# A change to a kernel

A Trainium2 kernel in raw Bass for eight cores. Each change is traced through the code before it is run; then its result is given, and at the end why.

## The inputs

From the reference program:

~~~python
D_MODEL = 1024
BATCH = 8
SEQ = 2048
DEPTH = 1
HEAD_DIM = 64
ATTN_GROUPS = ((128, 1), (512, 4), (2048, 16))
HEADS_PER_GROUP = 8
N_HEADS = HEADS_PER_GROUP * len(ATTN_GROUPS)
ATTN_WIDTH = N_HEADS * HEAD_DIM
ATTN_OUT = HEADS_PER_GROUP * HEAD_DIM
POOL_WINDOWS = (2, 4, 8, 16)
POOL_WIDTH = D_MODEL // 2
POOL_GROUP = POOL_WIDTH // len(POOL_WINDOWS)
D_FF = ((8 * D_MODEL // 3 + 255) // 256) * 256
ROPE_THETA = 10000.0
RMS_EPS = 1e-6
Q_BLOCK = 64
NEG_INF = -1e30
IN_SPLITS = (POOL_WIDTH, ATTN_WIDTH, ATTN_WIDTH, ATTN_WIDTH, D_MODEL, D_MODEL)
IN_WIDTH = sum(IN_SPLITS)
kernel_name = "hybrid_pool_dilated_attn_gated_encoder"
def setup_inputs(seed: int = 0) -> dict:
    key = jax.random.key(seed)
    ks = jax.random.split(key, 16)
    f32 = jnp.float32
    def w(k, shape, fan_in):
        return jax.random.normal(k, shape, f32) * (fan_in ** -0.5)
    def gain(k):
        return 1.0 + 0.05 * jax.random.normal(k, (DEPTH, D_MODEL), f32)
    return {
        "x": jax.random.normal(ks[0], (BATCH, SEQ, D_MODEL), f32),
        "norm_mix_pre": gain(ks[1]),
        "w_in": w(ks[2], (DEPTH, D_MODEL, IN_WIDTH), D_MODEL),
        "w_pool_grp": w(ks[3], (DEPTH, len(POOL_WINDOWS), POOL_GROUP, POOL_GROUP), POOL_GROUP),
        "pool_scale": 1.0 + 0.1 * jax.random.normal(ks[4], (DEPTH, POOL_WIDTH), f32),
        "w_pool_br": w(ks[5], (DEPTH, POOL_WIDTH, D_MODEL), POOL_WIDTH),
        "w_attn_br": w(ks[6], (DEPTH, ATTN_OUT, D_MODEL), ATTN_OUT),
        "w_out": w(ks[7], (DEPTH, D_MODEL, D_MODEL), D_MODEL),
        "norm_mix_post": gain(ks[8]),
        "norm_ffn_pre": gain(ks[9]),
        "w_ffn_gate": w(ks[10], (DEPTH, D_MODEL, D_FF), D_MODEL),
        "w_ffn_up": w(ks[11], (DEPTH, D_MODEL, D_FF), D_MODEL),
        "w_ffn_down": w(ks[12], (DEPTH, D_FF, D_MODEL), D_FF),
        "norm_ffn_post": gain(ks[13]),
    }
~~~

## The kernel

This version passes the check below. Parts that the changes do not touch are left out, as marked.

~~~python
import numpy as np
from collections import defaultdict
from contextlib import ExitStack
import concourse.bass as bass
import concourse.mybir as mybir
from concourse.bass_utils import run_bass_kernel_spmd
F32 = mybir.dt.float32
BF16 = mybir.dt.bfloat16
ALU = mybir.AluOpType
AF = mybir.ActivationFunctionType
S = 2048
D = 1024
NT = 16
# ... lines 14 to 19 left out
UNITS = [(jp, g) for jp in range(4) for g in range(3)]
GROUPS = [(jp, hh, g, list(range(b * (4 if g == 2 else 2), (b + 1) * (4 if g == 2 else 2))))
          for jp in range(4) for hh in range(2) for g in range(3) for b in range(4 if g == 2 else 8)]
NG = len(GROUPS)
LOOK = 4
NSG = 8
# ... lines 26 to 31 stand in the diff
        parts = [(0, 0, 8, 128), (0, 8, 128, 8)]
    if i == NT - 1:
# ... lines 34 to 39 left out
class Plan:
    def __init__(self):
        self.pe, self.act, self.dve, self.pool, self.sp = [], [], [], [], []
        self.turn = {}
        self.n_full = [0] * 8
        self.n_empty = [0] * 8
# ... lines 46 to 52 stand in the diff
    def fill(self, key, k, full=True):
        self.turn[key] = (k, self.n_full[k], self.n_empty[k])
# ... lines 55 to 59 left out
    def start(self):
# ... lines 61 to 63 left out
        self.held = []
# ... lines 65 to 69 left out
        self.unit_done = {}
        self.made = defaultdict(int)
# ... lines 72 to 78 stand in the diff
        for t in range(NT + 5):
            if 0 <= t - 4 < NT:
# ... lines 81 to 97 left out
    def charge(self, eng, us, after=None):
        begin = max(self.busy[eng], self.now() + 1.5 if after is None else after)
        self.busy[eng] = begin + us / 0.2155
        return self.busy[eng] + 0.4
    def stall(self, until):
        self.skew += max(0.0, until - self.now())
    def later(self, at, fn, tag=None):
        self.held.append((at, fn, tag))
        self.held.sort(key=lambda h: h[0])
# ... lines 107 to 112 stand in the diff
            self.n_bank += 1
            return k
        k = min((k for k in self.banks if k not in self.open_bank), key=lambda k: self.free_at.get(k, 0.0))
        self.stall(self.free_at.get(k, 0.0))
        return k
# ... lines 118 to 131 left out
    def qk_step(self, u, m, tb):
        k = self.bank()
        self.open_bank.append(k)
        self.fill(("qk", u, m, tb), k)
        for c in range(8):
            self.pe.append(("qk", u, m, tb, c))
# ... lines 138 to 156 stand in the diff
    def v_step(self, w, n2):
        k = self.bank()
        self.open_bank.append(k)
        self.fill(("v", w, n2), k)
# ... lines 161 to 174 left out
    def u_step(self, g, q, mid=None):
# ... lines 176 to 203 left out
        if tb in (0, 3):
# ... lines 205 to 215 left out
    def gate_step(self, n, act):
# ... lines 217 to 226 left out
        self.free_at[k] = self.charge("act", 0.59)
        yield 1.0
    def scores(self, i):
        jp, hh, g, tl = GROUPS[i]
# ... lines 231 to 236 stand in the diff
        self.pe.append(("S", i))
        self.clock += 1.0
        self.live.add(i)
        self.act.append(("exp", i))
# ... lines 241 to 248 stand in the diff
        w = v_slab(i)
        while self.made[("w", w)] < 8:
            assert self.run(1.0, lambda: self.pick(i))
        self.live.discard(i)
        while i not in self.masked:
# ... lines 254 to 258 left out
        self.stall(self.masked[i])
        self.pe.append(("PV", i))
        self.clock += 1.0
# ... lines 262 to 276 stand in the diff
                return self.todo.pop(n)[3]
        return None
    def attention(self):
# ... lines 280 to 284 left out
        self.masked = {}
        self.raw_gates = 0
        jobs = []
        def add(rel, due, units, *steps):
# ... lines 289 to 295 stand in the diff
        add(0, 12, 8.0, *slab(2))
        add(0, 13, 8.0, *unit(2))
        for u in range(3, 12):
            jp, g = UNITS[u]
# ... lines 300 to 304 left out
        for tb in range(4):
# ... lines 306 to 316 left out
        for tb in range(4):
# ... lines 318 to 381 left out
        for f, tb in FFN_REST:
# ... lines 383 to 398 left out
def build_program():
    nc = bass.Bass("TRN2", target_bir_lowering=False)
    def din(name, shape):
        return nc.dram_tensor(name, list(shape), F32, kind="ExternalInput").ap()
    x = din("x", (S, D))
    w_u = din("w_u", (128, 4096))
    w_qk = din("w_qk", (24, 128, 1024))
    w_v = din("w_v", (6, 128, 2048))
    w_gt = din("w_gt", (16, 128, 1024))
# ... lines 408 to 411 left out
    w_out = din("w_out", (D, D))
    gains = din("gains", (4, D))
    w_fg = din("w_fg", (NF, 128, 1024))
# ... lines 415 to 421 stand in the diff
    with ExitStack() as es:
        arena = es.enter_context(nc.sbuf_tensor("arena", [128, ARENA_WORDS], F32))
        ps = es.enter_context(nc.psum_tensor("ps", [128, 4096], F32))
        def sem(name):
# ... lines 426 to 439 stand in the diff
        u_in, pgrp_in, pb_in, ab_in = sem("u_in"), sem("pgrp_in"), sem("pb_in"), sem("ab_in")
        out_in, gain_in, d_in = sem("out_in"), sem("gain_in"), sem("d_in")
# ... lines 442 to 446 left out
        setup_done = sem("setup_done")
        g0_done = sem("g0_done")
        ones_done, zero_done = sem("ones_done"), sem("zero_done")
        cs_done = sem("cs_done")
        sq_done, ln_done, rs_done = sem("sq_done"), sem("ln_done"), sem("rs_done")
        hb_done = sem("hb_done")
        mask_done = sem("mask_done")
        den_ln, den_done = sem("den_ln"), sem("den_done")
        band_done = sem("band_done")
        sig_done = sem("sig_done")
        ms_done = sem("ms_done")
        p_sq, p_ln, p_rs = sem("p_sq"), sem("p_ln"), sem("p_rs")
        hb2_done = sem("hb2_done")
        e_exp, e_ln, e_inv = sem("e_exp"), sem("e_ln"), sem("e_inv")
        e_add = sem("e_add")
        f_sq, f_ln, f_rs = sem("f_sq"), sem("f_ln"), sem("f_rs")
# ... lines 463 to 466 left out
        def full(key):
            k, n_full, n_empty = plan.turn[key]
            return filled[k], n_full + 1
        def taken(key):
            k, n_full, n_empty = plan.turn[key]
            return emptied[k], n_empty + 1
# ... lines 473 to 478 left out
        def f32v(off, n):
            return arena[:, off:off + n]
        def bfv(off, nwords):
            return arena[:, off:off + nwords].bitcast(BF16)
        def bank(k, n=1):
            return ps[:, k * 512:(k + n) * 512]
        def where(key):
            return bank(plan.turn[key][0])
        O_HT = 0
        O_C1 = 8192
        O_SM = 13312
        A = 13824
        O_V = A + 4096
        O_QK = A + 16384
        O_WR = A + 28672
        O_WV = A + 32768
        O_CS = A + 34816
        O_OP = A + 28672
        hT = bfv(O_HT, 8192).rearrange("p (c t) -> p c t", c=8)
        ident = bfv(O_SM, 64)
# ... lines 499 to 503 left out
        g0 = f32v(A + 1536, 1024)
        hbf = [bfv(A + i * 512, 512) for i in range(3)]
        sqj = bfv(A + 2560, 512)
# ... lines 507 to 516 stand in the diff
        Wv = [bfv(O_WV + i * 1024, 1024).rearrange("p (c f) -> p c f", c=8) for i in range(2)]
        Wu = bfv(O_WV, 2048).rearrange("p (c f) -> p c f", c=8)
        Wpb = bfv(O_WV, 2048).rearrange("p (g d) -> p g d", g=4)
# ... lines 520 to 522 left out
        cosT = [f32v(O_CS + q * 1024, 512) for q in range(4)]
        sinT = [f32v(O_CS + q * 1024 + 512, 512) for q in range(4)]
        QT = [bfv(O_QK + s * 3072, 1024) for s in range(4)]
        KT = [[bfv(O_QK + s * 3072 + 1024 + h * 1024, 1024) for h in range(2)] for s in range(4)]
# ... lines 527 to 548 left out
        def first_of_unit(i):
            return i % 20 == (0, 8, 16)[GROUPS[i][2]] and GROUPS[i][1] == 0
        unit_end = {u: max(i for i in range(NG) if GROUPS[i][0] * 3 + GROUPS[i][2] == u) for u in range(12)}
# ... lines 552 to 563 stand in the diff
            def project(key, lhs, rhs, c):
                m = e.matmul(where(key), lhsT=lhs, rhs=rhs, start=(c == 0), stop=(c == 7))
                if c == 7:
                    m.then_inc(full(key)[0], 1)
            def gate(n, c):
                dc, tb, i = n // 8, (n // 2) % 4, n % 2
                s = (2 * dc + i) % 8
                if c == 0:
                    e.wait_ge(*room(("gate", n)))
                    if tb == 0:
                        e.wait_ge(w_in[s], 16 * ((7 if s < 4 else 1) + dc // 4))
                project(("gate", n), wring[s][:, c, :], hT[:, c, tb * 512:(tb + 1) * 512], c)
            for step in plan.pe:
                kind = step[0]
                if kind == "tr":
                    i = step[1]
                    if i == 0:
                        e.wait_ge(pk_in, 16)
# ... lines 582 to 588 left out
                elif kind == "qk":
                    _, u, mq, tb, c = step
                    key = step[:4]
                    s = (u % 2) * 2 + mq
                    if c == 0:
                        if room(key)[1]:
# ... lines 595 to 601 stand in the diff
                elif kind == "v":
                    _, w, n2, j, c = step
# ... lines 604 to 618 left out
                    if g == 0:
                        lh = hc[:, n * 128:(n + 1) * 128]
                    elif g == 1:
                        lh = hc.rearrange("p (l c) -> p c l", c=4)[:, n % 4, (n // 4) * 128:(n // 4 + 1) * 128]
                    else:
                        lh = hc.rearrange("p (a b c) -> p c b a", b=4, c=4)[:, n // 4, n % 4, :]
# ... lines 625 to 628 left out
                elif kind == "u":
                    _, g, q, h, j, c = step
# ... lines 631 to 640 left out
                elif kind == "band":
                    _, g, tb, j, n = step
# ... lines 643 to 645 left out
                    o, a, b, at = parts[n]
                    if j == 0 and n == 0:
# ... lines 648 to 653 left out
                        if g == 0 and tb == 0:
                            e.wait_ge(misc_in, 48)
# ... lines 656 to 659 left out
                elif kind == "grp":
                    _, g, tb = step
                    e.wait_ge(*room(step))
                    e.wait_ge(*taken(("band", g, tb)))
# ... lines 664 to 669 left out
                elif kind == "S":
                    i = step[1]
# ... lines 672 to 693 stand in the diff
                        mm = e.matmul(o, lhsT=KT[slot][hh][:, n * 128:(n + 1) * 128], rhs=r, start=True, stop=True)
                    mm.then_inc(full(step)[0], 1)
                elif kind == "PV":
# ... lines 697 to 703 stand in the diff
                        if w < 4:
                            e.wait_ge(ones_done, w + 1)
                    if g == 0 and tl[0] == 0:
                        for c in range(4):
                            e.wait_ge(*room(("o", jp * 2 + hh, c)))
                    e.wait_ge(mask_done, plan.order_of[("mask", i)] + 1)
                    pt = PT[i % 6]
# ... lines 711 to 729 stand in the diff
                for c in range(8):
# ... lines 731 to 789 left out
            for i in range(NT):
                if i % 4 == 0:
                    e.wait_ge(*taken(("ff", NF - 1, i // 4, 1)))
                for half in range(2):
                    key = ("dn", i, half)
                    e.wait_ge(*room(key))
                    for f in range(NF):
# ... lines 797 to 808 stand in the diff
                return (to.rearrange("p (c l) -> p c l", c=4)[:, :, tb * 128:(tb + 1) * 128],
                        [v.rearrange("p (l c) -> p c l", c=4) for v in of])
            return (to.rearrange("p (c b a) -> p c b a", c=4, b=4)[:, :, :, tb * 32:(tb + 1) * 32],
                    [v.rearrange("p (a b c) -> p c b a", b=4, c=4) for v in of])
        def den_of(h, c):
            hh = h % 2
# ... lines 815 to 818 left out
        def _(e):
# ... lines 820 to 822 left out
            def gate_out(n, act):
                e.wait_ge(*full(("gate", n)))
                if n == 0:
                    e.wait_ge(*full(("S", unit_end[9])))
                if n == 6:
                    e.wait_ge(*full(("S", unit_end[10])))
# ... lines 829 to 832 left out
            for step in plan.act:
# ... lines 834 to 840 left out
                elif kind == "rs":
                    _, a, b = step
                    n = rs_turn(a)
                    e.wait_ge(sq_done, b)
                    e.activation(out=stat[:, a:b], in_=sums[:, a:b], func=AF.Ln, bias=epsb, scale=1.0 / D).then_inc(ln_done, 1)
                    e.wait_ge(ln_done, n)
                    e.activation(out=stat[:, 16 + a:16 + b], in_=stat[:, a:b], func=AF.Exp, scale=-0.5).then_inc(rs_done, 1)
                elif kind == "v_out":
                    _, w, n2 = step
# ... lines 850 to 861 left out
                elif kind == "exp":
                    i = step[1]
# ... lines 864 to 870 stand in the diff
                    e.wait_ge(pv_done, 20 * h + 16 + c + 1)
                    if h:
                        e.wait_ge(*taken(("o", h - 1, c ^ 2)))
                    e.activation(out=d, in_=bank(c)[drow, :], func=AF.Ln).then_inc(den_ln, 1)
                    e.wait_ge(den_ln, 4 * h + c + 1)
                    e.activation(out=d, in_=d, func=AF.Exp, scale=-1.0).then_inc(den_done, 1)
                elif kind == "band_out":
                    _, g, tb = step
# ... lines 879 to 883 left out
                    if g == 1 and tb == 0:
                        e.wait_ge(*full(("S", unit_end[8])))
                    if g >= 2:
                        e.wait_ge(*full(("grp", g - 2, tb)))
                    a0, a1 = (8 if tb == 0 else 0), (504 if tb == 3 else 512)
# ... lines 889 to 962 left out
            for i in range(NT):
# ... lines 964 to 973 left out
                e.activation(out=rs, in_=sums[:, 49 + 2 * i:50 + 2 * i], func=AF.Ln, bias=stat[:, 80 + i:81 + i],
                             scale=1.0 / D).then_inc(f_ln, 1)
# ... lines 976 to 978 left out
        def _(e):
            e.memset(epsb, EPS).then_inc(setup_done, 1)
            e.memset(sums, 0.0).then_inc(setup_done, 1)
            e.wait_ge(g0_in, 16)
# ... lines 983 to 985 left out
            for step in plan.dve:
                kind = step[0]
                if kind == "hb":
# ... lines 989 to 994 left out
                    e.scalar_tensor_tensor(out=hbf[i % 3], in0=xring[i % 6], scalar=stat[:, 16 + i:17 + i], in1=g0,
                                           op0=ALU.mult, op1=ALU.mult).then_inc(hb_done, 1)
                elif kind == "ht":
                    i = step[1]
                    e.wait_ge(*full(("tr", i)))
                    e.tensor_copy(out=hT[:, :, i * 128:(i + 1) * 128],
                                  in_=where(("tr", i)).bitcast(BF16).rearrange("p (c t) -> p c t", c=8)
                                  ).then_inc(taken(("tr", i))[0], 1)
# ... lines 1003 to 1031 stand in the diff
                    e.wait_ge(den_done, 4 * h + c + 1)
                    e.tensor_tensor(out=oattnT[orow, h // 2, c * 512:(c + 1) * 512], in0=bank(c)[orow, :], in1=d,
                                    op=ALU.mult).then_inc(taken(("o", h, c))[0], 1)
                elif kind == "u_out":
                    _, g, q, h = step
# ... lines 1037 to 1041 left out
                    if g >= 2 and q == 0 and h == 0:
                        e.wait_ge(*full(("band", g - 2, 3)))
                    e.tensor_copy(out=u2[g % 2][:, i:i + 2, :],
                                  in_=where(key)[:, 0:256].rearrange("p (i f) -> p i f", i=2)).then_inc(taken(key)[0], 1)
                elif kind == "edge":
                    _, g, tb = step
# ... lines 1048 to 1050 left out
                    if g == 0:
                        e.wait_ge(misc_in, 48)
                    e.tensor_tensor(out=gT[g % 2][:, tb * 512 + c0:tb * 512 + c0 + 8], in0=where(key)[:, c0:c0 + 8],
                                    in1=icnt[:, g, v, :], op=ALU.mult).then_inc(taken(key)[0], 1)
                elif kind == "mix":
                    _, g, tb = step
# ... lines 1057 to 1060 left out
            for idx in range(32):
                dc, tb = divmod(idx, 4)
                for o in range(2):
# ... lines 1064 to 1073 left out
                    of = where(key)
                    if o == 1:
                        t, s = (v.rearrange("p (a b c) -> p a b c", b=4, c=4) for v in (t, s))
                        of = of.rearrange("p (c b a) -> p a b c", c=4, b=4)
# ... lines 1078 to 1137 left out
            def last(i):
# ... lines 1139 to 1146 left out
            for i in range(NT + 1):
                if i >= 1:
                    last(i - 1)
                if i < NT:
                    for half in range(2):
                        e.wait_ge(f_sq, 2 * i + half + 1)
                        if half == 0:
                            e.tensor_scalar(out=stat[:, 80 + i:81 + i], in0=sums[:, 48 + 2 * i:49 + 2 * i], scalar1=1.0 / D,
                                            scalar2=EPS, op0=ALU.mult, op1=ALU.add).then_inc(f_half, 1)
                        e.tensor_tensor(out=tile3[(2 * i) % 4][:, HALF[half]], in0=where(("dn", i, half)),
                                        in1=gain[2][:, HALF[half]], op=ALU.mult).then_inc(taken(("dn", i, half))[0], 1)
        @block.gpsimd
        def _(e):
            def load_v(w):
                e.dma_start(out=Wv[w % 2].rearrange("p c f -> p (c f)"), in_=w_v[w]).then_inc(v_in[w % 2], 16)
            def load_qk(u):
                for m in range(2):
                    s = (u % 2) * 2 + m
                    e.dma_start(out=wring[s].rearrange("p c f -> p (c f)"),
                                in_=w_qk[m * 12 + UNITS[u][1] * 4 + UNITS[u][0]]).then_inc(w_in[s], 16)
            def load_gates(dc):
                for i in range(2):
                    s = (2 * dc + i) % 8
                    e.dma_start(out=wring[s].rearrange("p c f -> p (c f)"), in_=w_gt[i * 8 + dc]).then_inc(w_in[s], 16)
            def load_ffn(f):
# ... lines 1172 to 1191 stand in the diff
            zeros(1)
            zeros(2)
            zeros(3)
            for q in range(4):
                for n in (32, 64):
                    if q == 2 and n == 32:
                        e.wait_ge(x_in[10 % 6], 16 * (10 // 6 + 1))
                        load_qk(0)
# ... lines 1200 to 1250 stand in the diff
                    load_v(step[1])
                elif kind == "w_u":
# ... lines 1253 to 1258 left out
                elif kind == "w_ab":
                    e.wait_ge(*full(("S", unit_end[8])))
# ... lines 1261 to 1286 left out
        def _(e):
            def load_x(i):
                e.dma_start(out=xring[i % 6], in_=x[i * 128:(i + 1) * 128, :]).then_inc(x_in[i % 6], 16)
            for i in range(NT):
# ... lines 1291 to 1295 left out
                if i == 0:
                    e.dma_start(out=g0[0:32, :], in_=gains[0:1, :].partition_broadcast(32)).then_inc(g0_in, 16)
                    e.dma_start(out=f32v(O_SM, 64), in_=c_pk[:, 0:64]).then_inc(pk_in, 16)
                if i == 9:
# ... lines 1300 to 1317 stand in the diff
            for j in range(3):
                e.dma_start(out=gain[j], in_=gains[j + 1:j + 2, :].partition_broadcast(128)).then_inc(gain_in, 16)
# ... lines 1320 to 1345 left out
def _constants():
# ... lines 1347 to 1356 left out
    ident = np.eye(128, dtype=f32)
    i_ = np.arange(128)[:, None]
    c_ = np.arange(128)[None, :]
    band = np.zeros((128, 4, 160), f32)
    icnt = np.zeros((4, 2, 8), f32)
    for g, r in enumerate(POOL_R):
# ... lines 1363 to 1371 left out
        band[:, g, 0:128] = diag[1]
        band[:, g, 128:136] = diag[0][:, 0:8]
# ... lines 1374 to 1391 stand in the diff
    if "nc" not in _CACHE:
        _CACHE["nc"] = build_program()
    return _CACHE["nc"]
def make_in_maps(inputs, n_cores=8):
    f = lambda a: np.ascontiguousarray(np.asarray(a, dtype=np.float32))
    consts = _constants()
    w_in = f(inputs["w_in"][0])
    def slabs(w, n):
        k = w.shape[1] // n
# ... lines 1401 to 1407 stand in the diff
        pscale=f(np.asarray(inputs["pool_scale"][0]).reshape(4, 128).T),
        w_pbr=f(inputs["w_pool_br"][0]),
# ... lines 1410 to 1432 left out
~~~

## The check

Each version is built for the chip and then run in the instruction-level simulator with its race detector on. The run must end, and the outputs must be finite and agree with the reference within bounds. A version can fail by a data race, a semaphore race, a deadlock, NaN or inf, wrong values, a read of memory that it has not written, or a refusal by the build. The simulator fills memory that was never written with NaN and refuses most reads of bytes that still belong to an earlier tile.

## Change 1, to the kernel above

~~~diff
--- before.py
+++ after.py
@@ -26,6 +26,19 @@
 def v_slab(i):
     jp, hh, g, tl = GROUPS[i]
     return (jp // 2) * 3 + g
+def window(g, n):
+    if g == 2:
+        return 0, 128
+    last, step = (NT - 1, 4) if g == 0 else (3, 16)
+    at = n if g == 0 else n % 4
+    lo = max(2 * step * at - step, 0)
+    return lo, min(2 * step * at + 3 * step, 2 * step * (last + 1)) - lo
+def columns(i):
+    jp, hh, g, tl = GROUPS[i]
+    at = [0]
+    for n in tl:
+        at.append(at[-1] + window(g, n)[1] * (16, 4, 1)[g])
+    return at
 def band_parts(i):
     parts = [(0, 0, 128, 0)]
     if i == 0:
@@ -46,7 +59,8 @@
         self.order_of = {}
         self.n_order = defaultdict(int)
         self.blocks = []
-        self.added = [0]
+        self.number_of = {}
+        self.added = {}
         self.start()
         self.attention()
         self.rest()
@@ -72,7 +86,8 @@
         self.cur = None
         ready = sorted([(2 * n2 + 6, 0, n2, self.v_step(0, n2)) for n2 in range(8)] +
                        [(4 * (n2 // 2) + 8, 1, n2, self.v_step(1, n2)) for n2 in range(8)] +
-                       [(max(4 * (n % 4) + 9, 17), 2, n, self.qk_step(0, n // 4, n % 4)) for n in range(8)],
+                       [(max(4 * n + 9, 17), 2, n, self.qk_step(0, 1, n)) for n in range(4)] +
+                       [(22, 2, n, self.qk_step(0, 0, n)) for n in range(4)],
                        key=lambda r: r[:3])
         def beside(t):
             return ready.pop(0)[3] if ready and ready[0][0] <= t else None
@@ -107,6 +122,9 @@
     def flush_held(self, upto):
         while self.held and self.held[0][0] <= upto:
             self.held.pop(0)[1]()
+    def flush_tag(self, tag):
+        while any(t[2] == tag for t in self.held):
+            self.flush_held(self.held[0][0])
     def bank(self):
         if self.in_turn:
             k = self.banks[self.n_bank % len(self.banks)]
@@ -138,19 +156,26 @@
             if c < 7:
                 yield 1.0
         n = len(self.blocks)
+        self.flush_tag(("add", n - 3))
         self.blocks.append((u, m, tb))
-        self.added.append(self.added[n] + 1 + m)
+        self.number_of[(u, m, tb)] = n
         self.dve.append(("sin", n))
         self.dve.append(("cos", n))
         self.sp.append(("swap", n))
+        if m == 0 and tb == 1:
+            self.sp.append(("keys", u))
         self.made[("u", u)] += 1
         self.open_bank.remove(k)
-        swapped = self.charge("dve", 0.69) + 4.0 / 0.2155
+        at = self.charge("dve", 0.69) + 3.0 / 0.2155
         self.free_at[k] = self.charge("dve", 0.69)
-        if m == 1 and tb == 3:
+        def add():
+            self.dve.append(("add", n))
+            self.added[n] = len(self.added) + 1
+            done = self.charge("dve", 0.8, at) + (4.6 / 0.2155 if m == 1 else 0.0)
+            self.unit_done[u] = max(self.unit_done.get(u, 0.0), done)
+        self.later(at, add, ("add", n))
+        if m == 0 and tb == 3:
             self.pool.append(("w_qk", u + 2) if u + 2 < 12 else ("w_gt", u - 10))
-        self.pool.append(("add", n))
-        self.unit_done[u] = self.charge("pool", 1.2 + 1.2 * m, swapped)
         if n == 95:
             self.pool += [("w_gt", 2), ("w_gt", 3)]
         yield 1.0
@@ -231,6 +256,9 @@
         u = jp * 3 + g
         while self.made[("u", u)] < 8:
             assert self.run(1.0, lambda: self.pick(i))
+        for n in range(len(self.blocks)):
+            if self.blocks[n][0] == u:
+                self.flush_tag(("add", n))
         self.stall(self.unit_done.get(u, 0.0))
         k = self.bank()
         self.fill(("S", i), k)
@@ -241,8 +269,8 @@
         at = self.free_at[k] = self.charge("act", 0.60)
         def mask():
             self.number("mask", i)
-            self.dve.append(("mask", i))
-            self.masked[i] = self.charge("dve", 0.42, at)
+            self.pool.append(("mask", i))
+            self.masked[i] = self.charge("pool", 0.8, at)
         self.later(at, mask)
     def values(self, i):
         jp, hh, g, tl = GROUPS[i]
@@ -262,15 +290,14 @@
         if g == 2:
             c = tl[0] // 4
             h = jp * 2 + hh
-            while any(t[2] == c for t in self.held):
-                self.flush_held(self.held[0][0])
+            self.flush_tag(("close", c))
             self.act.append(("den", h, c))
             self.charge("act", 0.59)
             at = self.charge("act", 0.63)
             def close():
                 self.dve.append(("close", h, c))
                 self.charge("dve", 0.69, at)
-            self.later(at + 3.0, close, c)
+            self.later(at + 3.0, close, ("close", c))
     def pick(self, i):
         for n, job in enumerate(self.todo):
             if job[0] <= i:
@@ -289,7 +316,7 @@
             for s in steps:
                 jobs.append([rel, due, len(jobs), s, units])
         def unit(u):
-            return [self.qk_step(u, m, tb) for m in range(2) for tb in range(4)]
+            return [self.qk_step(u, 1 - m, tb) for m in range(2) for tb in range(4)]
         def slab(w):
             return [self.v_step(w, n2) for n2 in range(8)]
         add(0, 5, 8.0, *unit(1))
@@ -415,7 +442,7 @@
     w_fu = din("w_fu", (NF, 128, 1024))
     w_fd = din("w_fd", (DFF, D))
     c_cs = din("c_cs", (32, 4096))
-    c_pk = din("c_pk", (128, 1664))
+    c_pk = din("c_pk", (128, 384))
     c_icnt = din("c_icnt", (1, 64))
     y = nc.dram_tensor("y", [S, D], F32, kind="ExternalOutput").ap()
     plan = Plan()
@@ -426,14 +453,15 @@
             return es.enter_context(nc.semaphore(name))
         def sems(name, n):
             return [sem("%s%d" % (name, i)) for i in range(n)]
+        ks_done = sem("ks_done")
         swapped = sems("swapped", 3)
-        ks_done = sem("ks_done")
         rope_done = sem("rope_done")
+        keys_in = sem("keys_in")
         filled = sems("filled", 8)
         emptied = sems("emptied", 8)
         pv_done = sem("pv_done")
         x_in = sems("x_in", 6)
-        g0_in, pk_in, mask_in, misc_in = sem("g0_in"), sem("pk_in"), sem("mask_in"), sem("misc_in")
+        g0_in, pk_in, misc_in = sem("g0_in"), sem("pk_in"), sem("misc_in")
         cs_in = sems("cs_in", 4)
         w_in = sems("w_in", 8)
         v_in = sems("v_in", 2)
@@ -507,10 +535,10 @@
         xring = [f32v(O_V + 6144 + i * 1024, 1024) for i in range(6)]
         band = bfv(O_C1 + 4608, 320).rearrange("p (g x) -> p g x", g=4)
         wgrp = [bfv(o, 64) for o in (O_C1 + 4928, O_C1 + 4992, O_C1 + 5056, O_SM + 192)]
-        masks = bfv(O_C1, 1280)
         kc = [f32v(O_WR + 2048 + i * 512, 512) for i in range(3)]
-        ks = [bfv(o, 256) for o in (O_WR + 3584, O_WR + 3840, O_C1 + 1280)]
-        ksw = [bfv(o, 256) for o in (O_C1 + 1536, O_C1 + 1792, A + 38912)]
+        ks = [bfv(o, 256) for o in (O_WR + 3584, O_WR + 3840, A + 38912)]
+        ksw = [bfv(O_C1 + 1024 + i * 256, 256) for i in range(3)]
+        KA = bfv(O_C1, 1024)
         den = [f32v(O_C1 + 2048 + i * 512, 512) for i in range(2)]
         PT = [bfv(O_C1 + 3072 + i * 256, 256) for i in range(6)]
         wring = [bfv(O_WR + i * 512, 512).rearrange("p (c f) -> p c f", c=8) for i in range(8)]
@@ -552,12 +580,27 @@
         slab_end = {w: max(i for i in range(NG) if v_slab(i) == w) for w in range(6)}
         slab_begin = {w: min(i for i in range(NG) if v_slab(i) == w) for w in range(6)}
         ff_order = FFN_EARLY + FFN_REST
-        def qwin(g, n):
-            if g == 0:
-                return min(max(8 * n - 4, 0), 112)
-            return min(max(32 * (n % 4) - 16, 0), 64)
         def rs_turn(i):
             return i + 1 if i < 4 else 5 + (i - 4) // 2
+        def band_halves(i):
+            jp, hh, g, tl = GROUPS[i]
+            at = columns(i)
+            if g == 2:
+                v = PT[i % 6].rearrange("p (m a) -> p m a", m=4)
+                return [(v[:, :, 0:64], [[0, 4], [1, 64]], 64, -1), (v[:, :, 64:128], [[0, 4], [-1, 64]], 0, 1)]
+            found = []
+            for m, n in enumerate(tl):
+                a0, w = window(g, n)
+                step = (4, 16)[g]
+                mid = 2 * step * (n if g == 0 else n % 4) + step - a0
+                v = PT[i % 6][:, at[m]:at[m + 1]].rearrange("p (d a) -> p d a", a=w)
+                if g == 0:
+                    v = v.rearrange("p (c b) a -> p c b a", c=4)
+                for a, b, sign in ((0, mid, 1), (mid, w, -1)):
+                    dims = [[sign, 4], [4 * sign, 4], [16 * sign, b - a]] if g == 0 else [[sign, 4], [4 * sign, b - a]]
+                    unit = (16, 4)[g]
+                    found.append((v[..., a:b], dims, 128 + unit * (a - mid) if sign > 0 else unit * (mid - a), -sign))
+            return found
         block = es.enter_context(nc.Block())
         @block.tensor
         def _(e):
@@ -595,7 +638,7 @@
                             e.wait_ge(*room(key))
                         if tb == 0:
                             e.wait_ge(w_in[s], 16 * (u // 2 + 1))
-                        if u == 0 and mq == 0:
+                        if u == 0 and mq == 1:
                             e.wait_ge(*taken(("tr", 4 * tb + 2)))
                             e.wait_ge(*taken(("tr", 4 * tb + 3)))
                     project(key, wring[s][:, c, :], hT[:, c, tb * 512:(tb + 1) * 512], c)
@@ -672,22 +715,20 @@
                     jp, hh, g, tl = GROUPS[i]
                     u = jp * 3 + g
                     slot = u % 4
-                    W = 512 // len(tl)
+                    at = columns(i)
                     if first_of_unit(i):
-                        e.wait_ge(rope_done, max(plan.added[n + 1] for n in range(96) if plan.blocks[n][0] == u))
-                        if u < 4:
-                            e.wait_ge(zero_done, 2 * u + 2)
+                        e.wait_ge(rope_done, max(plan.added[plan.number_of[(u, 0, tb)]] for tb in range(4)))
+                        e.wait_ge(keys_in, 64 * (u + 1))
                     e.wait_ge(*room(step))
                     Qv = QT[slot].rearrange("p (c b a) -> p c b a", c=4, b=4)
                     for m, n in enumerate(tl):
-                        o = where(step)[:, m * W:(m + 1) * W]
+                        o = where(step)[:, at[m]:at[m + 1]]
+                        a0, w = window(g, n)
                         if g == 0:
-                            a0 = qwin(0, n)
-                            r = Qv[:, :, :, a0:a0 + 16]
+                            r = Qv[:, :, :, a0:a0 + w]
                             o = o.rearrange("p (c b a) -> p c b a", c=4, b=4)
                         elif g == 1:
-                            a0 = qwin(1, n)
-                            r = Qv[:, n // 4, :, a0:a0 + 64]
+                            r = Qv[:, n // 4, :, a0:a0 + w]
                             o = o.rearrange("p (b a) -> p b a", b=4)
                         else:
                             r = Qv[:, n // 4, n % 4, :]
@@ -697,7 +738,7 @@
                     i = step[1]
                     jp, hh, g, tl = GROUPS[i]
                     w = v_slab(i)
-                    W = 512 // len(tl)
+                    at = columns(i)
                     if i == slab_begin[w]:
                         for s, v in latest([("v", w, n2) for n2 in range(8)]):
                             e.wait_ge(s, v)
@@ -711,19 +752,19 @@
                     for m, n in enumerate(tl):
                         nv = (n % 4) * 4 + n // 4 if g == 1 else n
                         lh = Vf[w % 4][:, (nv * 2 + jp % 2) * 192 + hh * 64:(nv * 2 + jp % 2) * 192 + hh * 64 + 128]
+                        a0, na = window(g, n)
+                        p = pt[:, at[m]:at[m + 1]]
                         if g == 0:
-                            a0 = qwin(0, n)
                             for c in range(4):
-                                mm = e.matmul(bank(c).rearrange("p (b a) -> p b a", b=4)[:, :, a0:a0 + 16], lhsT=lh,
-                                              rhs=pt[:, m * W + c * 64:m * W + (c + 1) * 64].rearrange("p (b a) -> p b a", b=4),
+                                mm = e.matmul(bank(c).rearrange("p (b a) -> p b a", b=4)[:, :, a0:a0 + na], lhsT=lh,
+                                              rhs=p.rearrange("p (c b a) -> p c b a", c=4, b=4)[:, c, :, :],
                                               start=(n == 0), stop=False, skip_group_check=True)
                         elif g == 1:
-                            a0 = qwin(1, n)
-                            mm = e.matmul(bank(n // 4).rearrange("p (b a) -> p b a", b=4)[:, :, a0:a0 + 64], lhsT=lh,
-                                          rhs=pt[:, m * W:(m + 1) * W].rearrange("p (b a) -> p b a", b=4),
+                            mm = e.matmul(bank(n // 4).rearrange("p (b a) -> p b a", b=4)[:, :, a0:a0 + na], lhsT=lh,
+                                          rhs=p.rearrange("p (b a) -> p b a", b=4),
                                           start=False, stop=False, skip_group_check=True)
                         else:
-                            mm = e.matmul(bank(n // 4)[:, (n % 4) * 128:(n % 4 + 1) * 128], lhsT=lh, rhs=pt[:, m * W:(m + 1) * W],
+                            mm = e.matmul(bank(n // 4)[:, (n % 4) * 128:(n % 4 + 1) * 128], lhsT=lh, rhs=p,
                                           start=False, stop=(m == len(tl) - 1), skip_group_check=True)
                     mm.then_inc(pv_done, 1)
             for n in range(plan.raw_gates, 7):
@@ -797,12 +838,11 @@
                         m = e.matmul(where(key), lhsT=hid[f][:, i * 128:(i + 1) * 128], rhs=Wd[:, f, HALF[half]],
                                      start=(f == 0), stop=(f == NF - 1))
                     m.then_inc(full(key)[0], 1)
-        def rotated(n, h):
+        def rotated(n):
             u, m, tb = plan.blocks[n]
             g = UNITS[u][1]
-            pr = slice(64 * h, 64 * h + 64) if m else slice(0, 128)
-            to = (KT[u % 4][h] if m else QT[u % 4])[pr, :]
-            of = [kc[n % 3][pr, :], ksw[n % 3][pr, :]]
+            to = KA if m else QT[u % 4]
+            of = [kc[n % 3], ksw[n % 3]]
             if m == 1 and g == 0:
                 return to[:, tb * 512:(tb + 1) * 512], of
             if m == 1 and g == 1:
@@ -864,7 +904,9 @@
                     e.wait_ge(*full(("S", i)))
                     if i >= 6:
                         e.wait_ge(pv_done, i - 5)
-                    e.activation(out=PT[i % 6], in_=where(("S", i)), func=AF.Exp, scale=0.125).then_inc(taken(("S", i))[0], 1)
+                    w = columns(i)[-1]
+                    e.activation(out=PT[i % 6][:, 0:w], in_=where(("S", i))[:, 0:w], func=AF.Exp,
+                                 scale=0.125).then_inc(taken(("S", i))[0], 1)
                 elif kind == "den":
                     _, h, c = step
                     d, orow, drow = den_of(h, c)
@@ -1003,29 +1045,30 @@
                 elif kind == "sin":
                     n = step[1]
                     u, m, tb = plan.blocks[n]
-                    key = ("qk", u, m, tb)
-                    e.wait_ge(*full(key))
-                    if u == 0 and m == 0:
+                    e.wait_ge(*full(("qk", u, m, tb)))
+                    if u == 0 and m == 1:
                         e.wait_ge(cs_done, 2 * tb + 2)
                     if n >= 3:
-                        e.wait_ge(swapped[n % 3], 64 * (n // 3))
-                    e.tensor_tensor(out=ks[n % 3], in0=where(key), in1=sinT[tb], op=ALU.mult).then_inc(ks_done, 1)
+                        e.wait_ge(swapped[n % 3], 32 * (n // 3))
+                    e.tensor_tensor(out=ks[n % 3], in0=where(("qk", u, m, tb)), in1=sinT[tb], op=ALU.mult).then_inc(ks_done, 1)
                 elif kind == "cos":
                     n = step[1]
                     u, m, tb = plan.blocks[n]
                     key = ("qk", u, m, tb)
                     if n >= 3:
-                        e.wait_ge(rope_done, plan.added[n - 2])
+                        e.wait_ge(rope_done, plan.added[n - 3])
                     e.tensor_tensor(out=kc[n % 3], in0=where(key), in1=cosT[tb], op=ALU.mult).then_inc(taken(key)[0], 1)
-                elif kind == "mask":
-                    i = step[1]
-                    g, tl = GROUPS[i][2], GROUPS[i][3]
-                    e.wait_ge(*taken(("S", i)))
-                    if i == 0:
-                        e.wait_ge(mask_in, 16)
-                    nt = (NT, 4, 0)[g]
-                    m0 = 2048 if g == 2 else g * 1024 + (0 if tl[0] % nt == 0 else (512 if tl[-1] % nt == nt - 1 else 256))
-                    e.tensor_tensor(out=PT[i % 6], in0=PT[i % 6], in1=masks[:, m0:m0 + 512], op=ALU.mult).then_inc(mask_done, 1)
+                elif kind == "add":
+                    n = step[1]
+                    u, m, tb = plan.blocks[n]
+                    e.wait_ge(swapped[n % 3], 32 * (n // 3 + 1))
+                    e.wait_ge(*taken(("qk", u, m, tb)))
+                    if m == 0 and u >= 4 and tb == 0:
+                        e.wait_ge(*full(("S", unit_end[u - 4])))
+                    if m == 1 and u and tb == 0:
+                        e.wait_ge(keys_in, 64 * u)
+                    to, of = rotated(n)
+                    e.tensor_tensor(out=to, in0=of[0], in1=of[1], op=ALU.add).then_inc(rope_done, 1)
                 elif kind == "close":
                     _, h, c = step
                     d, orow, drow = den_of(h, c)
@@ -1172,20 +1215,17 @@
                 for i, src in enumerate((w_fg, w_fu)):
                     s = (2 * f + i) % 8
                     e.dma_start(out=fring[s].rearrange("p c f -> p (c f)"), in_=src[f]).then_inc(f_in[s], 16)
+            nought = e.to_reg(0.0)
             def ones(s):
                 v = Vf[s].rearrange("p (n j x) -> p n j x", n=NT, j=2)
                 e.memset(v[:, :, :, 64:128], 1.0).then_inc(ones_done, 1)
             def zeros(s):
-                for h in range(2):
-                    if s or h:
-                        e.wait_ge(zero_done, 2 * s + h)
-                    e.memset(KT[s][h][64 - 64 * h:128 - 64 * h, :], 0.0).then_inc(zero_done, 1)
+                e.memset(bfv(O_QK + s * 3072 + 1024, 2048), 0.0).then_inc(zero_done, 1)
             ones(0)
             e.wait_ge(x_in[0], 16)
             load_v(0)
             e.wait_ge(g0_done, 2)
             ones(1)
-            e.wait_ge(ones_done, 2)
             zeros(0)
             e.wait_ge(x_in[3], 16)
             load_v(1)
@@ -1200,51 +1240,45 @@
                     if n == 32:
                         e.wait_ge(cs_in[q], 16)
                     if q == 0 and n == 32:
-                        e.wait_ge(zero_done, 8)
+                        e.wait_ge(zero_done, 4)
                     if q or n == 64:
                         e.wait_ge(cs_done, 2 * q + n // 32 - 1)
                     if n == 32:
-                        e.tensor_copy(out=cosT[q][32:64, :], in_=cosT[q][0:32, :])
-                        e.tensor_scalar(out=sinT[q][32:64, :], in0=sinT[q][0:32, :], scalar1=-1.0, scalar2=None,
-                                        op0=ALU.mult).then_inc(cs_done, 1)
-                    else:
                         e.tensor_copy(out=arena[n:2 * n, O_CS + q * 1024:O_CS + (q + 1) * 1024],
                                       in_=arena[0:n, O_CS + q * 1024:O_CS + (q + 1) * 1024]).then_inc(cs_done, 1)
+                    else:
+                        e.tensor_copy(out=cosT[q][64:128, :], in_=cosT[q][0:64, :])
+                        e.tensor_scalar(out=sinT[q][64:128, :], in0=sinT[q][0:64, :], scalar1=-1.0, scalar2=None,
+                                        op0=ALU.mult).then_inc(cs_done, 1)
             e.wait_ge(x_in[14 % 6], 16 * (14 // 6 + 1))
             load_qk(1)
             for g in range(4):
                 e.dma_start(out=wgrp[g], in_=w_pgrp[g * 128:(g + 1) * 128, :]).then_inc(pgrp_in, 16)
-            added = 0
             for step in plan.pool:
                 kind = step[0]
-                if kind == "ones":
+                if kind == "mask":
+                    i = step[1]
+                    e.wait_ge(*taken(("S", i)))
+                    halves = band_halves(i)
+                    for v, pattern, base, slope in halves:
+                        m = e.affine_select(out=v, in_=v, pattern=pattern, compare_op=ALU.is_ge, fill=nought,
+                                            base=base, channel_multiplier=slope)
+                    m.then_inc(mask_done, 1)
+                elif kind == "ones":
                     if step[1] == 2:
                         e.wait_ge(hb_done, NT)
-                        e.wait_ge(rope_done, max(added, 1))
+                        e.wait_ge(cs_done, 8)
                     ones(step[1])
-                elif kind == "add":
-                    n = step[1]
-                    u, m, tb = plan.blocks[n]
-                    added = plan.added[n + 1]
-                    if n == 0:
-                        e.wait_ge(cs_done, 8)
-                    e.wait_ge(swapped[n % 3], 64 * (n // 3 + 1))
-                    e.wait_ge(*taken(("qk", u, m, tb)))
-                    if u >= 4 and tb == 0:
-                        e.wait_ge(*full(("S", unit_end[u - 4])))
-                    for h in range(1 + m):
-                        if n:
-                            e.wait_ge(rope_done, plan.added[n] + h)
-                        to, of = rotated(n, h)
-                        e.tensor_tensor(out=to, in0=of[0], in1=of[1], op=ALU.add).then_inc(rope_done, 1)
                 elif kind == "w_qk":
                     e.wait_ge(*full(("qk", step[1] - 2, 1, 3)))
+                    e.wait_ge(*full(("qk", step[1] - 2, 0, 3)))
                     load_qk(step[1])
                 elif kind == "w_gt":
                     if step[1] < 2:
                         e.wait_ge(*full(("qk", step[1] + 10, 1, 3)))
+                        e.wait_ge(*full(("qk", step[1] + 10, 0, 3)))
                     else:
-                        e.wait_ge(rope_done, plan.added[96])
+                        e.wait_ge(rope_done, 96)
                     load_gates(step[1])
                 elif kind == "w_v":
                     e.wait_ge(*full(("v", step[1] - 2, 7)))
@@ -1300,18 +1334,29 @@
                     for q in range(4):
                         e.dma_start(out=arena[0:32, O_CS + q * 1024:O_CS + (q + 1) * 1024],
                                     in_=c_cs[:, q * 1024:(q + 1) * 1024]).then_inc(cs_in[q], 16)
-            e.dma_start(out=f32v(O_C1, 1280), in_=c_pk[:, 384:1664]).then_inc(mask_in, 16)
             e.dma_start(out=f32v(O_C1 + 4608, 320), in_=c_pk[:, 64:384]).then_inc(misc_in, 16)
             e.dma_start(out=psc, in_=pscale).then_inc(misc_in, 16)
             e.dma_start(out=f32v(O_SM + 128, 64), in_=c_icnt.partition_broadcast(128)).then_inc(misc_in, 16)
-            for _, n in plan.sp:
-                u, m, tb = plan.blocks[n]
-                e.wait_ge(ks_done, n + 1)
-                if n >= 3:
-                    e.wait_ge(rope_done, plan.added[n - 2])
-                for p in range(0, 128, 32):
-                    e.dma_start(out=ksw[n % 3][p ^ 32:(p ^ 32) + 32, :], in_=ks[n % 3][p:p + 32, :]).then_inc(swapped[n % 3], 16)
-            e.wait_ge(rope_done, plan.added[96])
+            for kind, at in plan.sp:
+                if kind == "swap":
+                    n = at
+                    e.wait_ge(ks_done, n + 1)
+                    if n >= 3:
+                        e.wait_ge(rope_done, plan.added[n - 3])
+                    for p in (0, 64):
+                        e.dma_start(out=ksw[n % 3][64 - p:128 - p, :], in_=ks[n % 3][p:p + 64, :]).then_inc(swapped[n % 3], 16)
+                elif kind == "keys":
+                    u = at
+                    e.wait_ge(rope_done, max(plan.added[plan.number_of[(u, 1, tb)]] for tb in range(4)))
+                    if u < 4:
+                        e.wait_ge(zero_done, u + 1)
+                    else:
+                        e.wait_ge(*full(("S", unit_end[u - 4])))
+                    for p in range(0, 128, 32):
+                        h = (p // 32) % 2
+                        e.dma_start(out=KT[u % 4][h][p:p + 32, :], in_=KA[p:p + 32, :]).then_inc(keys_in, 16)
+            e.wait_ge(rope_done, 96)
+            e.wait_ge(keys_in, 64 * 12)
             e.wait_ge(mask_done, NG)
             for c in range(4):
                 e.wait_ge(*taken(("o", 7, c)))
@@ -1374,18 +1419,7 @@
         band[:, g, 136:144] = diag[2][:, 120:128]
         band[:, g, 144:152] = (np.abs(i_ - 128 - c_) <= r)[:, 0:8]
         band[:, g, 152:160] = (np.abs(i_ + 128 - c_) <= r)[:, 120:128]
-    ii = np.arange(128)[:, None, None, None]
-    a16 = np.arange(16)[None, None, None, :]
-    b4 = np.arange(4)[None, None, :, None]
-    c4 = np.arange(4)[None, :, None, None]
-    def m0(off):
-        return (np.abs(ii - (16 * (a16 + off) + 4 * b4 + c4)) <= 64).astype(f32).reshape(128, 256)
-    def m1(off):
-        a64 = np.arange(64)[None, None, :]
-        return (np.abs(ii[:, 0] - (4 * (a64 + off) + b4[:, 0].reshape(1, 4, 1))) <= 64).astype(f32).reshape(128, 256)
-    m2 = (np.abs(i_ - c_) <= 64).astype(f32)
-    c_mask = np.concatenate([m0(0), m0(-4), m0(-4), m0(-8), m1(0), m1(-16), m1(-16), m1(-32), m2, m2, m2, m2], axis=1)
-    bits = np.concatenate([ident, band.reshape(128, -1), c_mask], axis=1).astype(f32).view(np.uint32) >> 16
+    bits = np.concatenate([ident, band.reshape(128, -1)], axis=1).astype(f32).view(np.uint32) >> 16
     c_pk = (bits[:, 0::2] | (bits[:, 1::2] << 16)).astype(np.uint32).view(f32)
     return dict(c_cs=c_cs, c_pk=c_pk, c_icnt=icnt.reshape(1, -1))
 def _get_nc():
@@ -1401,7 +1435,7 @@
         return w.reshape(8, 128, k, n).transpose(2, 1, 0, 3).reshape(k, 128, 8 * n)
     shared = dict(
         w_u=slabs(w_in[:, 0:512], 512)[0],
-        w_qk=slabs(w_in[:, 512:3584], 128),
+        w_qk=slabs(w_in[:, 512:3584].reshape(D, 24, 2, 2, 32).transpose(0, 1, 3, 2, 4).reshape(D, 3072), 128),
         w_v=slabs(w_in[:, 3584:5120], 256)[[0, 2, 4, 1, 3, 5]],
         w_gt=slabs(w_in[:, 5120:7168], 128),
         w_pgrp=f(inputs["w_pool_grp"][0]).reshape(512, 128),
~~~

### Trace

1. Diff in order. `window`/`columns` give query ranges and column offsets. Plan: `added` becomes a dict; K (m=1) is projected before Q (m=0); `flush_tag` added; rope adds move Pool→DVE through `later`; masks move DVE→Pool; SP gains `keys`. `c_pk` shrinks to 384 and `mask_in` goes. `keys_in` is new. `masks` is replaced by `KA` (O_C1..+1024); ks/ksw move. `band_halves` is new. PE uses variable widths; exp writes only `w` columns. Pool zeroes whole KT pairs, builds cos/sin in another order and runs `affine_select`. SP swaps halves of 64 rows. Host: constants trimmed, `w_qk` columns permuted.

2. Widths. g=0: lo=max(8n-4,0), hi=min(8n+12,128): n=0 gives 0..12, n=7 gives 52..68, n=15 gives 116..128. Times 16: 192, 256, 192. tl=[0,1] makes `at`=[0,192,448]; a middle pair fills 512; [14,15] gives 448. g=1: at=0 gives 0..48, at=1 16..80, at=3 80..128; times 4: 192, 256, 192. g=2: four times 128. None exceeds one bank. Exp reads and writes `0:w`, and PV reads `at[m]:at[m+1]`, so no stale PT column is read.

3. PV accumulation with narrower first writes. `start=(n == 0)` writes 12 of each 128 a-columns and clears the bank's bits. n=1 covers a=4..20, adds at 4..12 and overwrites the rest; the Trainium skill's PSUM page states that bit rule per column. All 128 columns get written by n=15.

4. Mask algebra. g=0, n=1: a0=4, mid=8+4-4=8, w=16. First half: base 128+16·(0-8)=0, value 16a+4b+c-p. The query relative to the key block is q=16a-64+4b+c, and p-q≤64 means 16a+4b+c-p≥0: equal. Second half: base 0, slope +1, negative steps, p-(16a'+4b+c)≥0 with q=64+16a'+..: q-p≤64. The opposite bounds hold by range (q<64 first, p-q≤63 second). n=0: mid=4, base 64, q=16a+..: correct. g=1 is the same with unit 4; g=2 uses 64-p+a and p-a'. Dims match `p c b a`, three free dims. The operands are SBUF, which Pool can reach. The acceptance of `v[..., a:b]` and of `to_reg(0.0)` is not shown in the printed lines.

5. Mask ordering. Pool waits `taken(("S", i))`, set by exp; `mask_done` sits on the last select. Does it cover the earlier ones? Each Q7 core takes its share in order, and completion needs all eight cores; the selects touch disjoint columns of the same partitions. PV waits `mask_done`, and exp i waits `pv_done` i-5 before reusing PT[i%6]. Ordered.

6. Rope layout. Host order (half, head, 32) puts half h' of head h at rows 64h'+32h. Tables: rows 32:64 copy 0:32, then 64:128 copy 0:64 with sin negated. Swap sends ks[0:64]→ksw[64:128] and ks[64:128]→ksw[0:64]. Row 0 gets x0·cos - x1·sin, row 64 x1·cos + x0·sin. Keys rows 0 and 64 go to head 0, 32 and 96 to head 1; the other rows stay zero from `zeros`. Scores per head are right. DVE waits `cs_done` 2tb+2 at u=0, m=1, now the first blocks; the n=64 copy waits 2q+1. The tensor_copy ahead of the incrementing tensor_scalar is covered as in step 5.

7. Rings of three. sin n waits `swapped[n%3]` ≥ 32·(n//3): n=3 waits 32, so swap 0 has read ks[0]. cos n and swap n wait rope_done of add n-3, which read kc and ksw. add n waits 32·(n//3+1) and the cos release. Is add n-3 ahead of cos n on DVE? `flush_tag(("add", n - 3))` runs before the appends. `at` grows with n, so adds stay in order and `added` is n+1; `rope_done` 96 is all adds.

8. KA is single. The add for (u,1,0) waits `keys_in` 64u; the keys DMAs of u wait for all four K adds. So the four DMAs of u+1 are issued only after those of u have counted to 64(u+1): no mixed count. KT reuse waits `full(("S", unit_end[u - 4]))`, or `zero_done` u+1 for u<4. PE waits both Q adds and `keys_in` 64(u+1). QT reuse waits S of u-4 at tb=0.

9. Could SP stall itself? Keys u sits after swap 8u+5 and needs add 8u+3. That add is flushed before sin 8u+6 and needs swap 8u+3, already issued. sin 8u+5 needs swap 8u+2. No cycle. Unit 11's keys likewise need add 91.

10. Could Pool stall with masks behind it? `w_qk` waits qk on PE, whose earlier PVs have masks queued earlier on Pool. `w_gt` 2 waits `rope_done` 96 but is appended while add 95 is still held, about 19 slots later (1.5+3.2+0.4+13.9). A cycle needs a DVE step before add 95 that waits on PE work behind a PV whose mask follows `w_gt`. A PV trails its S by a few groups; with fillers near 7 slots a group, that is likely some 25 slots. The fence leaves room but is not structural; the job table is left out, so this stays the main doubt.

11. Memory. KA 0..1024, ksw 1024..1792, den from 2048: disjoint in C1. ks[2] at A+38912 takes ksw[2]'s old 256 words, right after the tables. KT zero covers both heads (2048 words), after K-free start. 64+320=384 words matches `c_pk`. KA's four 512-column blocks are written before keys reads them.

12. DVE add: f32 plus bf16 to bf16, both inputs from partition 0, so no quadrant difference. The three free dims match gate operands already on DVE.

13. Weighing: no race, bad value or unwritten read follows. The riskiest new access is the single KA overwritten for the next unit, closed by `e.wait_ge(keys_in, 64 * u)`; the residual risk is the `w_gt` wait of step 10 and builder acceptance of `affine_select`. The forecast is a pass.

Verdict before the run: it passes the check (chance of passing: 77 in 100).

### Result

The version deadlocked.

~~~text
DeadlockException: Deadlock detected!
simulate(): machine quiescent with 5 timeline(s) still parked — deadlock:
  Core 0: PL waits for DVE, DVE waits for PE, PE waits for PL.
  Core 0: PL is stuck at I-12545 (EventSemaphore, just before kernel.py:1213): rope_done (Sem104) is 95 and must be >= 96. DVE I-10828 (TensorTensor, kernel.py:1071) would add 1, but comes 4 instructions after I-10824, where DVE is stuck.
  Core 0: DVE is stuck at I-10824 (EventSemaphore, just before kernel.py:1087): filled7 (Sem113) is 65 and must be >= 66. PE I-3353 (Matmult, kernel.py:680) would add 1, but comes 14 instructions after I-3339, where PE is stuck; 70 more instructions would add to it.
  Core 0: PE is stuck at I-3339 (EventSemaphore, just before kernel.py:763): mask_done (Sem182) is 128 and must be >= 129. PL I-12555 (TensorScalarAffineSelect, kernel.py:1264) would add 1, but comes 10 instructions after I-12545, where PL is stuck; 31 more instructions would add to it.
  Core 0: ACT is stuck at I-8793 (EventSemaphore, just before kernel.py:908): filled6 (Sem112) is 69 and must be >= 70. PE I-3367 (Matmult, kernel.py:735) would add 1, but comes 28 instructions after I-3339, where PE is stuck; 70 more instructions would add to it.
  Core 0: SP is stuck at I-13307 (EventSemaphore, just after kernel.py:1347): rope_done (Sem104) is 95 and must be >= 96. DVE I-10828 (TensorTensor, kernel.py:1071) would add 1, but comes 4 instructions after I-10824, where DVE is stuck.
~~~

## Trying a fix

Step 10 found this cycle. Pool's `w_gt` 2 wait has `rope_done` 95 of 96; DVE, short of add 95, waits for `filled7` 66; PE waits for `mask_done` 129, behind Pool's wait. The loads must enter Pool's plan when the held `add` 95 enters DVE's.

~~~diff
--- before.py
+++ after.py
@@ -174,9 +174,9 @@
             done = self.charge("dve", 0.8, at) + (4.6 / 0.2155 if m == 1 else 0.0)
             self.unit_done[u] = max(self.unit_done.get(u, 0.0), done)
+            if n == 95:
+                self.pool += [("w_gt", 2), ("w_gt", 3)]
         self.later(at, add, ("add", n))
         if m == 0 and tb == 3:
             self.pool.append(("w_qk", u + 2) if u + 2 < 12 else ("w_gt", u - 10))
-        if n == 95:
-            self.pool += [("w_gt", 2), ("w_gt", 3)]
         yield 1.0
     def v_step(self, w, n2):
~~~

DVE steps planned before add 95 can need only PE work already planned, and `values` plans each PV after its mask, so those masks now precede `w_gt` 2 on Pool. The wait and the load counts stay. The added risk is small: the two loads move later among Pool's steps. A left-out job with a similar early wait, or a fault in the last groups that the deadlock hid, could still fail the run. Chance of passing: 85 in 100.

The patched version passed the check.

The run shows no deadlock and a passing check; the patched version was not run on a chip. The patch cures the fault, with `rope_done` 96 kept. It gives up the early place of the two loads on Pool. That DVE steps before add 95 need "only PE work already planned" rests partly on left-out lines. Calling `flush_tag(("add", 95))` before the old append would be another place.

## Why change 1 failed

A wait may enter an in-order queue only after the step that satisfies it has entered its own queue, when steps planned in between put work behind the wait that the producer's queue needs. The rule comes from the in-order streams: `self.later(at, add, ("add", n))` deferred the producer, while the append of `w_gt` stayed immediate.

In the earlier kernel the add was itself a Pool step appended before `("w_gt", 2)`, and masks ran on DVE. A chip would hang too: the waits are real semaphore waits on in-order instruction streams, and the Trainium skill's hang page names unsatisfiable waits as a cause.

The trace in hindsight. Step 10 found the right place and the right fence, then let it go: "The fence leaves room but is not structural". It assumed that a PV trails its S by some 25 slots, a figure built on a guessed number of groups and a guessed filler density, and set that against a hold of about 19 slots. The 19 slots are the figure for an idle DVE, not a bound: `charge` starts at `max(self.busy[eng], ...)`, so a busy DVE lengthens the hold. The printed lines showed the inversion: the Pool append is immediate, while the `add` and `mask` closures are both deferred. The margin should have counted as an open fault.

Step 10's sentence on `w_qk` rests on append order, and the patched version passes with that wait unchanged. Step 9 checked SP for such a cycle, and the runs do not contradict it. Step 13 put KA first, where nothing failed, and kept the `w_gt` wait as a residual risk; its forecast of a pass was false.

To carry over. When a producer's step is deferred in a planner, look for each wait on it that is appended to its queue before that step. Either append the wait after the step, or show that nothing planned in between puts work behind the wait that the producer's queue needs, as step 9 did for `keys` on SP. Do this above all when the same change moves other engines' prerequisites (here the masks) onto the waiting queue.
